# A change to a kernel

A Trainium2 kernel in Tile. Each change is traced through the code before it is run; then its result is given, and at the end why.

## The inputs

From the reference program:

~~~python
D_MODEL = 1024
BATCH = 1
SEQ = 256
DEPTH = 2
MEM_LEN = 256
POOL_WIDTH = 512
POOL_GROUPS = 4
POOL_WINDOWS = (2, 4, 8, 16)
POOL_GROUP_DIM = POOL_WIDTH // POOL_GROUPS
SGU_WIDTH = 512
SGU_GROUPS = 4
SGU_GROUP_DIM = SGU_WIDTH // SGU_GROUPS
CHUNK = 128
IN_COLS = POOL_WIDTH + 2 * SGU_WIDTH + 2 * D_MODEL
XATTN_HEADS = 4
XATTN_HEAD_DIM = D_MODEL // XATTN_HEADS
D_FF = 2816
N_EXPERTS = 8
TOP_K = 2
D_FF_EXPERT = 3584
N_DENSE = (DEPTH + 1) // 2
N_MOE = DEPTH // 2
EPS = 1e-6
kernel_name = "hybrid_pool_sgu_xattn_moe_trunk"
_drawn_inputs = setup_inputs
def setup_inputs(seed: int = 0) -> dict:
    key = jax.random.key(seed)
    ks = jax.random.split(key, 32)
    f32 = jnp.float32
    def nrm(k, shape, scale):
        return jax.random.normal(k, shape, f32) * scale
    def gain(k, shape):
        return 1.0 + 0.02 * jax.random.normal(k, shape, f32)
    return {
        "x": nrm(ks[0], (BATCH, SEQ, D_MODEL), 1.0),
        "mem": nrm(ks[1], (BATCH, MEM_LEN, D_MODEL), 1.0),
        "norm_mem": gain(ks[2], (D_MODEL,)),
        "norm_mix": gain(ks[3], (DEPTH, D_MODEL)),
        "w_in": nrm(ks[4], (DEPTH, D_MODEL, IN_COLS), D_MODEL ** -0.5),
        "pool_mix": nrm(ks[5], (DEPTH, POOL_GROUPS, POOL_GROUP_DIM, POOL_GROUP_DIM), POOL_GROUP_DIM ** -0.5),
        "pool_scale": 1.0 + 0.1 * jax.random.normal(ks[6], (DEPTH, POOL_WIDTH), f32),
        "sgu_ln_g": gain(ks[7], (DEPTH, SGU_WIDTH)),
        "sgu_ln_b": nrm(ks[8], (DEPTH, SGU_WIDTH), 0.02),
        "w_spatial": nrm(ks[9], (DEPTH, SGU_GROUPS, CHUNK, CHUNK), CHUNK ** -0.5),
        "b_spatial": 1.0 + 0.1 * jax.random.normal(ks[10], (DEPTH, SGU_GROUPS, CHUNK), f32),
        "w_branch_a": nrm(ks[11], (DEPTH, POOL_WIDTH, D_MODEL), POOL_WIDTH ** -0.5),
        "w_branch_b": nrm(ks[12], (DEPTH, SGU_WIDTH, D_MODEL), SGU_WIDTH ** -0.5),
        "w_out": nrm(ks[13], (DEPTH, D_MODEL, D_MODEL), D_MODEL ** -0.5),
        "norm_xattn": gain(ks[14], (DEPTH, D_MODEL)),
        "w_xq": nrm(ks[15], (DEPTH, D_MODEL, D_MODEL), D_MODEL ** -0.5),
        "w_xkv": nrm(ks[16], (DEPTH, D_MODEL, 2 * D_MODEL), D_MODEL ** -0.5),
        "w_xo": nrm(ks[17], (DEPTH, D_MODEL, D_MODEL), D_MODEL ** -0.5),
        "norm_ffn": gain(ks[18], (DEPTH, D_MODEL)),
        "w_ff_gu": nrm(ks[19], (N_DENSE, D_MODEL, 2 * D_FF), D_MODEL ** -0.5),
        "w_ff_down": nrm(ks[20], (N_DENSE, D_FF, D_MODEL), D_FF ** -0.5),
        "w_router": nrm(ks[21], (N_MOE, D_MODEL, N_EXPERTS), D_MODEL ** -0.5),
        "w_moe_gu": nrm(ks[22], (N_MOE, N_EXPERTS, D_MODEL, 2 * D_FF_EXPERT), D_MODEL ** -0.5),
        "w_moe_down": nrm(ks[23], (N_MOE, N_EXPERTS, D_FF_EXPERT, D_MODEL), D_FF_EXPERT ** -0.5),
        "norm_final": gain(ks[24], (D_MODEL,)),
    }
def setup_inputs(seed=0):
    import zlib
    import numpy as np
    out = dict(_drawn_inputs(seed))
    spreads = {}
    factors = {'norm_mem': 4.905,
     'sgu_ln_g': 4.553,
     'sgu_ln_b': 4.648,
     'norm_xattn': 8.0,
     'norm_final': 8.166,
     'norm_ffn': 2.996}
    for name, (base, spread) in spreads.items():
        noise = np.random.default_rng([zlib.crc32(name.encode()), seed]).standard_normal(out[name].shape)
        drawn = base * np.exp(spread * noise) if base else spread * noise
        out[name] = __import__('jax').numpy.asarray(drawn.astype(out[name].dtype))
    for name, factor in factors.items():
        out[name] = (out[name] * factor).astype(out[name].dtype)
    return out
~~~

## The kernel

This version passes the check below.

~~~python
from contextlib import ExitStack
import numpy as np
import concourse.bass as bass
import concourse.tile as tile
from concourse import mybir
from concourse.bass import ds
from concourse._compat import with_exitstack
F32 = mybir.dt.float32
F32R = mybir.dt.float32r
I32 = mybir.dt.int32
U32 = mybir.dt.uint32
AF = mybir.ActivationFunctionType
ALU = mybir.AluOpType
AX = mybir.AxisListType
PSUM = bass.MemoryType.PSUM
D = 1024
T = 256
NT = 2
KB = 8
DEPTH = 2
HEADS = 4
D_FF = 2816
NE = 8
D_FE = 3584
EPS = 1e-6
WINDOWS = (2, 4, 8, 16)
BIG = 4096.0
NJ = D_FF // 256
EJ = D_FE // 512
EC = 6 * EJ
C_B0 = 0
C_B1 = C_B0 + 512
C_OFF = C_B1 + 512
C_TRI = C_OFF + 64
C_IOTA = C_TRI + 128
C_END = C_IOTA + 128
S_WSP = 0
S_MIX = 512
S_END = 1024
V_SCALE = 0
V_BSP = 4
V_END = 8
WEIGHT_BUFS = {"raw": 8, "whi": 7, "wlo": 7}
ACT_BUFS = {"w4": 5, "w2": 9, "r8": 4, "sel": 2}
class Trunk:
    def __init__(self, ctx, tc, a, out):
        self.tc, self.nc, self.a, self.out = tc, tc.nc, a, out
        ep = ctx.enter_context
        self.cp = ep(tc.tile_pool(name="const", bufs=1))
        self.wp = Slots(ep(tc.tile_pool(name="weights", bufs=1)), WEIGHT_BUFS)
        self.ap = Slots(ep(tc.tile_pool(name="act", bufs=1)), ACT_BUFS)
        self.sp = ep(tc.tile_pool(name="small", bufs=4))
        self.pp = ep(tc.tile_pool(name="psum", bufs=8, space=PSUM))
        self.cst = self.cp.tile([128, C_END], F32, name="cst")
        self.x = [self.cp.tile([128, D], F32, name=f"x{t}") for t in range(NT)]
        self.nhalf = self.cp.tile([128, 1], F32, name="nhalf")
        self.ident = self.cp.tile([128, 128], F32, name="ident")
        self.scl = self.cp.tile([128, DEPTH * V_END], F32, name="scl")
        self.mem_r = [self.cp.tile([128, 1], F32, name=f"mem_r{t}") for t in range(NT)]
    def bank(self):
        return self.pp.tile([128, 512], F32, name="bank", tag="bank")
    def small(self, n, dt=F32):
        return self.sp.tile([128, n], dt, name=f"small{n}", tag=f"small{n}{dt}")
    def weights(self, src):
        nc = self.nc
        raw = self.wp.tile([128, 2048], F32, name="raw", tag="raw")
        nc.sync.dma_start(raw, src)
        res = []
        for h in range(2):
            r = raw[:, h * 1024:(h + 1) * 1024]
            hi = self.wp.tile([128, 2, 512], F32R, name="whi")
            lo = self.wp.tile([128, 2, 512], F32R, name="wlo")
            nc.scalar.activation(hi.rearrange("p a b -> p (a b)"), r, AF.Copy)
            nc.vector.tensor_tensor(lo.rearrange("p a b -> p (a b)"), r,
                                    hi.rearrange("p a b -> p (a b)").bitcast(F32),
                                    op=ALU.subtract)
            res.append((hi, lo))
        return res
    def mm3(self, ps, a, w, start, stop):
        mm = self.nc.tensor.matmul
        mm(ps, a[0], w[0], start=start, stop=False)
        mm(ps, a[0], w[1], start=False, stop=False)
        mm(ps, a[1], w[0], start=False, stop=stop)
    def split(self, hi, lo, src):
        self.nc.scalar.activation(hi, src, AF.Copy)
        self.nc.vector.tensor_tensor(lo, src, hi.bitcast(F32), op=ALU.subtract)
    def chunks(self, w, idx):
        res = []
        for i in idx:
            res += self.weights(w[i])
        return res
    def accumulate(self, ps, lhs, halves, k0=0, first=True, last=True):
        n = 2 * len(halves)
        for j in range(n):
            hi, lo = halves[j // 2]
            self.mm3(ps, lhs(k0 + j), (hi[:, j % 2], lo[:, j % 2]), first and j == 0, last and j == n - 1)
        return ps
    def block(self, lhs, w, i, nchunk, halves=()):
        halves = list(halves)
        def one(t):
            if not halves:
                halves.extend(self.chunks(w, range(i * nchunk, (i + 1) * nchunk)))
            return self.accumulate(self.bank(), lhs[t], halves)
        return [lambda: one(0), lambda: one(1)]
    def rstd(self, ms, r=None):
        v = self.small(1)
        self.nc.vector.tensor_scalar_add(v, ms, EPS)
        r = self.small(1) if r is None else r
        self.nc.gpsimd.tensor_tensor(r, v, self.nhalf, op=ALU.pow)
        return r
    def gain(self, pool, row):
        g = pool.tile([128, D], F32, name="gain", tag="w4")
        self.nc.sync.dma_start(g, bass.AP(tensor=row.tensor, offset=row.offset,
                                          ap=[[0, 128], [1, D]]))
        return g
    def rms(self, pool, x, g):
        nc = self.nc
        hn = pool.tile([128, D], F32, name="hn", tag="w4")
        ms = self.small(1)
        nc.scalar.activation(hn, x, AF.Square, scale=1.0 / 32.0, accum_out=ms)
        r = self.rstd(ms)
        nc.vector.scalar_tensor_tensor(hn, x, r, g, op0=ALU.mult, op1=ALU.mult)
        return hn
    def new_t(self, pool, tag="r8"):
        v = pool.tile([128, 2, KB, 128], F32R, name="tsplit", tag=tag)
        return v[:, 0], v[:, 1]
    def transpose_half(self, src, q, dst, scale=None):
        ps = self.bank()
        for i in range(4):
            k = 4 * q + i
            self.nc.tensor.transpose(ps[:, i * 128:(i + 1) * 128], src[:, k * 128:(k + 1) * 128], self.ident)
        h = dst[0][:, 4 * q:4 * q + 4].rearrange("p a b -> p (a b)")
        l = dst[1][:, 4 * q:4 * q + 4].rearrange("p a b -> p (a b)")
        if scale is None:
            self.split(h, l, ps)
        else:
            self.nc.scalar.activation(h, ps, AF.Copy, scale=scale)
            self.nc.vector.scalar_tensor_tensor(l, ps, scale, h.bitcast(F32), op0=ALU.mult, op1=ALU.subtract)
    def transposed(self, pool, src, tag="r8"):
        dst = self.new_t(pool, tag)
        for q in range(2):
            self.transpose_half(src, q, dst)
        return self.by_block(*dst)
    @staticmethod
    def by_block(hi, lo):
        return lambda k: (hi[:, k], lo[:, k])
    @staticmethod
    def by_cols(hi, lo, t):
        return lambda k: (hi[:, k, t * 128:(t + 1) * 128], lo[:, k, t * 128:(t + 1) * 128])
    def residual(self, ps, t, n):
        xs = self.x[t][:, n * 512:(n + 1) * 512]
        self.nc.vector.tensor_tensor(xs, xs, ps, op=ALU.add)
    def mixer_params(self, l):
        nc, a, P = self.nc, self.a, self.ap
        prm = P.tile([128, S_END], F32, name="prm", tag="w4")
        nc.sync.dma_start(prm, a["prm"][l])
        lnp = P.tile([128, 2, 512], F32, name="lnp", tag="w4")
        row = a["ln"][l]
        nc.sync.dma_start(lnp.rearrange("p a b -> p (a b)"),
                          bass.AP(tensor=row.tensor, offset=row.offset, ap=[[0, 128], [1, 1024]]))
        wsp = P.tile([128, 4, 128], F32, name="wsp", tag="w2")
        nc.gpsimd.affine_select(wsp, prm[:, S_WSP:S_WSP + 512].rearrange("p (g t) -> p g t", g=4),
                                pattern=[[0, 4], [1, 128]], compare_op=ALU.is_ge, fill=0.0,
                                base=0, channel_multiplier=-1)
        return prm, lnp, wsp
    def mixer(self, l, h, prm, lnp, wsp):
        nc, a, P = self.nc, self.a, self.ap
        w = a["w_in"][l]
        c = self.cst
        def act(ps, func, name, scale=1.0):
            s = P.tile([128, 512], F32, name=name, tag="w2")
            nc.scalar.activation(s, ps, func, scale=scale)
            return s
        p = [act(f(), AF.Copy, "p") for f in self.block(h, w, 0, 2)]
        ga = [[act(f(), AF.Tanh, "gate", 0.5) for f in self.block(h, w, 3, 2)]]
        pooled = []
        for q in range(2):
            ps = self.bank()
            for i in range(2):
                g = 2 * q + i
                cs = slice(g * 128, (g + 1) * 128)
                o = i * 256
                nc.tensor.matmul(ps[:, o:o + 128], p[0][:, cs],
                                 c[:, C_B0 + g * 128:C_B0 + (g + 1) * 128], start=True, stop=True)
                nc.tensor.matmul(ps[:, o + 128:o + 256], p[1][:, cs],
                                 c[:, C_B1 + g * 128:C_B1 + (g + 1) * 128], start=True, stop=False)
                nc.tensor.matmul(ps[:, o + 128:o + 144], p[0][:, cs],
                                 c[:, C_OFF + g * 16:C_OFF + (g + 1) * 16], start=False, stop=True)
            pooled.append(act(ps, AF.Copy, "pooled"))
        ga.append([act(f(), AF.Tanh, "gate", 0.5) for f in self.block(h, w, 4, 2)])
        asp = P.tile([128, 2, 4, T], F32R, name="asp", tag="r8")
        for q in range(2):
            ps = self.bank()
            for i in range(2):
                g = 2 * q + i
                nc.tensor.matmul(ps[:, i * 256:(i + 1) * 256],
                                 prm[:, S_MIX + g * 128:S_MIX + (g + 1) * 128],
                                 pooled[q][:, i * 256:(i + 1) * 256], start=True, stop=True)
            for i in range(2):
                g = 2 * q + i
                sc = self.scl[:, V_END * l + V_SCALE + g:V_END * l + V_SCALE + g + 1]
                pi = ps[:, i * 256:(i + 1) * 256]
                nc.scalar.activation(asp[:, 0, g], pi, AF.Copy, scale=sc)
                nc.vector.scalar_tensor_tensor(asp[:, 1, g], pi, sc, asp[:, 0, g].bitcast(F32),
                                               op0=ALU.mult, op1=ALU.subtract)
        us = [act(f(), AF.Gelu_apprx_tanh, "u") for f in self.block(h, w, 1, 2)]
        m = [P.tile([128, D], F32, name="m", tag="w4") for _ in range(NT)]
        av = [self.by_cols(asp[:, 0], asp[:, 1], t) for t in range(NT)]
        for n in range(2):
            for t, f in enumerate(self.block(av, a["w_branch_a"][l], n, 1)):
                nc.vector.scalar_tensor_tensor(m[t][:, n * 512:(n + 1) * 512], ga[n][t], 1.0, f(),
                                               op0=ALU.add, op1=ALU.mult)
        vn = []
        for f in self.block(h, w, 2, 2):
            v = act(f(), AF.Gelu_apprx_tanh, "vn")
            st = self.small(6)
            nc.vector.bn_stats(st, v)
            mv = self.small(2)
            nc.vector.bn_aggr(mv, st)
            r = self.rstd(mv[:, 1:2])
            nc.vector.tensor_scalar(v, v, mv[:, 0:1], r, op0=ALU.subtract, op1=ALU.mult)
            nc.vector.tensor_tensor(v, v, lnp[:, 0], op=ALU.mult)
            nc.vector.tensor_tensor(v, v, lnp[:, 1], op=ALU.add)
            vn.append(v)
        gb = [[act(f(), AF.Tanh, "gate", 0.5) for f in self.block(h, w, 5, 2)]]
        for t in range(NT):
            ps = self.bank()
            for g in range(4):
                cs = slice(g * 128, (g + 1) * 128)
                nc.tensor.matmul(ps[:, cs], wsp[:, g], vn[t][:, cs], start=True, stop=True)
            for g in range(4):
                cs = slice(g * 128, (g + 1) * 128)
                nc.vector.scalar_tensor_tensor(us[t][:, cs], ps[:, cs],
                                               self.scl[:, V_END * l + V_BSP + g:V_END * l + V_BSP + g + 1], us[t][:, cs],
                                               op0=ALU.add, op1=ALU.mult)
        last = self.block(h, w, 6, 2)
        gb.append([act(last[0](), AF.Tanh, "gate", 0.5)])
        ssp = P.tile([128, 2, 4, T], F32R, name="ssp", tag="r8")
        for t in range(NT):
            ps = self.bank()
            for g in range(4):
                cs = slice(g * 128, (g + 1) * 128)
                nc.tensor.transpose(ps[:, cs], us[t][:, cs], self.ident)
            tcs = slice(t * 128, (t + 1) * 128)
            self.split(ssp[:, 0, :, tcs], ssp[:, 1, :, tcs], ps.rearrange("p (a b) -> p a b", a=4))
        gb[1].append(act(last[1](), AF.Tanh, "gate", 0.5))
        sv = [self.by_cols(ssp[:, 0], ssp[:, 1], t) for t in range(NT)]
        mt = []
        def turn(t, q):
            if q == 0:
                mt.append(self.new_t(P))
            self.transpose_half(m[t], q, mt[t], 0.5)
        for n in range(2):
            for t, f in enumerate(self.block(sv, a["w_branch_b"][l], n, 1)):
                ps = f()
                if n == 1:
                    turn(t, 0)
                nc.vector.scalar_tensor_tensor(gb[n][t], gb[n][t], 1.0, ps, op0=ALU.add, op1=ALU.mult)
                ms = m[t][:, n * 512:(n + 1) * 512]
                nc.vector.tensor_tensor(ms, ms, gb[n][t], op=ALU.add)
        out = self.out_proj(mt, a["w_out"][l])
        out(0, 0)
        turn(0, 1)
        out(1, 0)
        turn(1, 1)
        out(0, 1)
        out(1, 1)
    def out_proj(self, lhs, w):
        halves, ys = {}, {}
        def out(t, kh):
            for n in range(2):
                if (kh, n) not in halves:
                    halves[kh, n] = self.weights(w[2 * kh + n])
                if kh == 0:
                    ys[t, n] = self.bank()
                self.accumulate(ys[t, n], self.by_block(*lhs[t]), halves[kh, n], 4 * kh, kh == 0, kh == 1)
                if kh == 1:
                    self.residual(ys[t, n], t, n)
        return out
    def to_fp32_transposed(self, ps, dst, scale):
        s = self.ap.tile([128, 512], F32, name="td", tag="w2")
        self.nc.scalar.activation(s, ps, AF.Copy, scale=scale)
        pt = self.bank()
        for i in range(4):
            self.nc.tensor.transpose(pt[:, i * 128:(i + 1) * 128], s[:, i * 128:(i + 1) * 128], self.ident)
        self.nc.vector.tensor_copy(dst, pt.rearrange("p (a b) -> p a b", a=4))
    def keys(self, l, n, halves=()):
        def one(t, f):
            ps = f()
            if (n, t) == (0, 0):
                self.kt = self.wp.tile([128, KB, 256], F32, name="kt", tag="raw")
            self.to_fp32_transposed(ps, self.kt[:, 4 * n:4 * n + 4, t * 128:(t + 1) * 128], self.mem_r[t])
        fs = self.block(self.mem_t, self.a["w_xkv"][l], n, 2, halves)
        return [lambda: one(0, fs[0]), lambda: one(1, fs[1])]
    def values(self, l, n):
        def one(t, f):
            ps = f()
            if (n, t) == (0, 0):
                self.v = self.wp.tile([128, NT, D], F32, name="v", tag="raw")
            self.nc.scalar.activation(self.v[:, t, n * 512:(n + 1) * 512], ps, AF.Copy, scale=self.mem_r[t])
        fs = self.block(self.mem_t, self.a["w_xkv"][l], 2 + n, 2)
        return [lambda: one(0, fs[0]), lambda: one(1, fs[1])]
    def attend(self, q, hp, ot):
        nc, P = self.nc, self.ap
        s = P.tile([128, 512], F32, name="td", tag="w2")
        nc.scalar.activation(s, q, AF.Copy)
        yield
        pt = self.bank()
        for i in range(4):
            nc.tensor.transpose(pt[:, i * 128:(i + 1) * 128], s[:, i * 128:(i + 1) * 128], self.ident)
        qt = P.tile([128, 4, 128], F32, name="qt", tag="w2")
        nc.vector.tensor_copy(qt, pt.rearrange("p (a b) -> p a b", a=4))
        yield
        sc = self.bank()
        for i in range(2):
            for b in range(2):
                nc.tensor.matmul(sc[:, i * 256:(i + 1) * 256], qt[:, 2 * i + b],
                                 self.kt[:, 4 * hp + 2 * i + b], start=b == 0, stop=b == 1)
        mx = self.small(2)
        nc.vector.tensor_reduce(mx, sc.rearrange("p (i m) -> p i m", i=2), axis=AX.X, op=ALU.max)
        nm = self.small(2)
        nc.vector.tensor_scalar_mul(nm, mx, -1.0 / 16.0)
        pr = P.tile([128, 512], F32, name="pr", tag="w2")
        sm = self.small(2)
        for i in range(2):
            nc.scalar.activation(pr[:, i * 256:(i + 1) * 256], sc[:, i * 256:(i + 1) * 256], AF.Exp,
                                 bias=nm[:, i:i + 1], scale=1.0 / 16.0, accum_out=sm[:, i:i + 1])
        rc = self.small(2)
        nc.vector.reciprocal(rc, sm)
        for i in range(2):
            nc.vector.tensor_scalar_mul(pr[:, i * 256:(i + 1) * 256], pr[:, i * 256:(i + 1) * 256],
                                        rc[:, i:i + 1])
        yield
        pt = self.bank()
        for i in range(4):
            nc.tensor.transpose(pt[:, i * 128:(i + 1) * 128], pr[:, i * 128:(i + 1) * 128], self.ident)
        prt = P.tile([128, 4, 128], F32, name="prt", tag="w2")
        nc.vector.tensor_copy(prt, pt.rearrange("p (a b) -> p a b", a=4))
        yield
        po = self.bank()
        for i in range(2):
            for b in range(2):
                o = (2 * i + b) * 128
                for mb in range(2):
                    nc.tensor.matmul(po[:, o:o + 128], self.v[:, mb, hp * 512 + o:hp * 512 + o + 128],
                                     prt[:, 2 * i + mb], start=mb == 0, stop=mb == 1)
        self.split(ot[0][:, 4 * hp:4 * hp + 4].rearrange("p a b -> p (a b)"),
                   ot[1][:, 4 * hp:4 * hp + 4].rearrange("p a b -> p (a b)"), po)
        yield
    def attention(self, l, h, fill):
        a, P = self.a, self.ap
        fill = list(fill)
        ots = [None, None]
        ch = {}
        def start(hp, t, f):
            ps = f()
            if ots[t] is None:
                ots[t] = self.new_t(P)
            ch[hp, t] = self.attend(ps, hp, ots[t])
            next(ch[hp, t])
        def step(*which):
            for c in which:
                next(ch[c])
        def filler():
            if fill:
                fill.pop(0)()
        q0 = self.block(h, a["w_xq"][l], 0, 2)
        q1 = self.block(h, a["w_xq"][l], 1, 2)
        out = self.out_proj(ots, a["w_xo"][l])
        start(0, 0, q0[0])
        start(0, 1, q0[1])
        step((0, 0))
        start(1, 0, q1[0])
        step((0, 0), (0, 1))
        start(1, 1, q1[1])
        step((0, 1), (0, 0), (1, 0))
        filler()
        step((0, 1), (1, 0), (1, 1))
        filler()
        while len(fill) > 1:
            filler()
        step((0, 0), (1, 1))
        filler()
        step((0, 1), (1, 0))
        out(0, 0)
        step((1, 1))
        out(1, 0)
        step((1, 0), (1, 1))
        out(0, 1)
        return lambda: out(1, 1)
    def gate(self, pool, g, u, n):
        s = pool.tile([128, n * 128], F32, name="sg", tag="w2")
        self.nc.scalar.activation(s, g, AF.Silu)
        self.nc.vector.tensor_tensor(s, s, u, op=ALU.mult)
        return s
    def turn(self, pool, s, n):
        ps = self.bank()
        for i in range(n):
            self.nc.tensor.transpose(ps[:, i * 128:(i + 1) * 128], s[:, i * 128:(i + 1) * 128], self.ident)
        hi = pool.tile([128, n, 128], F32R, name="hghi", tag="w2")
        lo = pool.tile([128, n, 128], F32R, name="hglo", tag="w2")
        self.split(hi.rearrange("p a b -> p (a b)"), lo.rearrange("p a b -> p (a b)"), ps[:, :n * 128])
        return hi, lo
    def dense_ffn(self, l, h):
        a, P = self.a, self.ap
        y = [[self.bank() for _ in range(2)] for _ in range(NT)]
        def down(j, hg):
            halves = self.weights(a["w_ff_down"][l // 2][j])
            for t in range(NT):
                for i, (hi, lo) in enumerate(halves):
                    for n in range(2):
                        self.mm3(y[t][n], (hg[t][0][:, i], hg[t][1][:, i]), (hi[:, n], lo[:, n]),
                                 j == 0 and i == 0, j == NJ - 1 and i == 1)
                if j == NJ - 1:
                    for n in range(2):
                        self.residual(y[t][n], t, n)
        prev = None
        for j in range(NJ):
            sg = []
            for f in self.block(h, a["w_ff_gu"][l // 2], j, 2):
                ps = f()
                sg.append(self.gate(P, ps[:, :256], ps[:, 256:], 2))
            if prev is not None:
                down(j - 1, prev)
            prev = [self.turn(P, s, 2) for s in sg]
        down(NJ - 1, prev)
    def moe(self, l, last):
        nc, tc, a, P = self.nc, self.tc, self.a, self.ap
        li = l // 2
        c = self.cst
        w_moe = a["w_moe"][li]
        tri = c[:, C_TRI:C_TRI + 128]
        iota = c[:, C_IOTA:C_IOTA + 128]
        wr = P.tile([128, KB * NE], F32, name="wr")
        nc.sync.dma_start(wr, a["w_router"][li])
        ones = P.tile([128, 128], F32, name="ones")
        nc.vector.memset(ones, 1.0)
        g = self.gain(P, a["norm_ffn"][l])
        xs = [P.tile([128, D], F32, name="xs", tag="w4") for _ in range(NT)]
        htd = [P.tile([128, 2, D], F32R, name="htd", tag="r8") for _ in range(NT)]
        rs = [None, None]
        def scaled(t):
            for n in range(2):
                cs = slice(n * 512, (n + 1) * 512)
                nc.vector.tensor_tensor(xs[t][:, cs], self.x[t][:, cs], g[:, cs], op=ALU.mult)
            ms = self.small(1)
            nc.scalar.activation(htd[t][:, 0], self.x[t], AF.Square, scale=1.0 / 32.0, accum_out=ms)
            rs[t] = self.rstd(ms, P.tile([128, 1], F32, name=f"rs{t}"))
            nc.scalar.activation(htd[t][:, 0], xs[t], AF.Copy, scale=rs[t])
        scaled(0)
        last()
        scaled(1)
        lg = P.tile([128, NT, NE], F32, name="lg")
        for t in range(NT):
            ht = P.tile([128, KB, 128], F32, name="ht", tag="w4")
            for q in range(2):
                ps = self.bank()
                for i in range(4):
                    k = 4 * q + i
                    nc.tensor.transpose(ps[:, i * 128:(i + 1) * 128], xs[t][:, k * 128:(k + 1) * 128], self.ident)
                hq = ht[:, 4 * q:4 * q + 4].rearrange("p a b -> p (a b)")
                if q == 0:
                    nc.scalar.activation(hq, ps, AF.Copy)
                else:
                    nc.vector.tensor_copy(hq, ps)
            ps = self.bank()
            for k in range(KB):
                nc.tensor.matmul(ps[:, :NE], ht[:, k], wr[:, k * NE:(k + 1) * NE], start=k == 0, stop=k == KB - 1)
            nc.vector.tensor_scalar_mul(lg[:, t], ps[:, :NE], rs[t])
        mx = P.tile([128, NT, NE], F32, name="mx")
        ix = P.tile([128, NT, NE], U32, name="ix")
        for t in range(NT):
            nc.vector.max(mx[:, t], lg[:, t])
            nc.vector.max_index(ix[:, t], mx[:, t], lg[:, t])
        fx = P.tile([128, NT, NE], F32, name="fx")
        nc.vector.tensor_copy(fx, ix)
        oh = P.tile([128, NT, 2, NE], F32, name="oh")
        nc.vector.tensor_tensor(oh, iota[:, None, None, :NE].to_broadcast([128, NT, 2, NE]),
                                fx[:, :, 0:2, None].to_broadcast([128, NT, 2, NE]), op=ALU.is_equal)
        mask = P.tile([128, NT, NE], F32, name="mask")
        nc.vector.tensor_tensor(mask, oh[:, :, 0], oh[:, :, 1], op=ALU.add)
        ps = self.bank()
        nc.tensor.matmul(ps[:, 0:NE], tri, mask[:, 0], start=True, stop=True)
        nc.tensor.matmul(ps[:, NE:2 * NE], tri, mask[:, 1], start=True, stop=False)
        nc.tensor.matmul(ps[:, NE:2 * NE], ones, mask[:, 0], start=False, stop=True)
        nc.tensor.matmul(ps[:, 2 * NE:3 * NE], ones, mask[:, 0], start=True, stop=False)
        nc.tensor.matmul(ps[:, 2 * NE:3 * NE], ones, mask[:, 1], start=False, stop=True)
        pos = P.tile([128, NT, NE], F32, name="pos")
        nc.vector.tensor_scalar(pos, mask, -BIG, BIG, op0=ALU.mult, op1=ALU.add)
        nc.vector.tensor_tensor(pos, pos, ps[:, :NT * NE].rearrange("p (t e) -> p t e", t=NT), op=ALU.add)
        for t in range(NT):
            nc.vector.scalar_tensor_tensor(htd[t][:, 1], xs[t], rs[t], htd[t][:, 0].bitcast(F32),
                                           op0=ALU.mult, op1=ALU.subtract)
        most = self.small(1)
        nc.vector.tensor_reduce(most, ps[:, 2 * NE:3 * NE], axis=AX.X, op=ALU.max)
        count = P.tile([128, 1], I32, name="count")
        nc.vector.tensor_copy(count, most)
        gt = P.tile([128, NT, 2], F32, name="gt")
        nc.vector.tensor_tensor(gt, mx[:, :, 0:2], mx[:, :, 0:1].to_broadcast([128, NT, 2]), op=ALU.subtract)
        nc.scalar.activation(gt, gt, AF.Exp)
        sm = self.small(NT)
        nc.vector.tensor_reduce(sm, gt, axis=AX.X, op=ALU.add)
        nc.vector.reciprocal(sm, sm)
        nc.vector.tensor_tensor(gt, gt, sm[:, :, None].to_broadcast([128, NT, 2]), op=ALU.mult)
        nc.vector.tensor_tensor(oh, oh, gt[:, :, :, None].to_broadcast([128, NT, 2, NE]), op=ALU.mult)
        comb = P.tile([128, NT, NE], F32, name="comb")
        nc.vector.tensor_tensor(comb, oh[:, :, 0], oh[:, :, 1], op=ALU.add)
        def choose(pcol):
            sel = []
            for t in range(NT):
                s = P.tile([128, 128], F32R, name="sel")
                nc.vector.tensor_scalar(s, iota, pcol[t], None, op0=ALU.is_equal)
                sel.append(s)
            return sel
        def slots(sel, ccol):
            ps = self.bank()
            st = P.tile([128, T], F32R, name="selt", tag="w2")
            for t in range(NT):
                nc.tensor.transpose(ps[:, t * 128:(t + 1) * 128], sel[t].bitcast(F32), self.ident)
            for t in range(NT):
                nc.tensor.matmul(ps[:, 256:257], sel[t].bitcast(F32), ccol[t], start=t == 0, stop=t == 1)
            nc.vector.tensor_copy(st, ps[:, :T])
            cs = self.small(1)
            nc.vector.tensor_copy(cs, ps[:, 256:257])
            return st, cs
        def gather(sel):
            xg = P.tile([128, 2, KB, 128], F32R, name="xg", tag="r8")
            for v in range(2):
                for q in range(2):
                    ps = self.bank()
                    for i in range(4):
                        k = 4 * q + i
                        for t in range(NT):
                            nc.tensor.matmul(ps[:, i * 128:(i + 1) * 128], htd[t][:, v, k * 128:(k + 1) * 128],
                                             sel[t], start=t == 0, stop=t == 1)
                    dst = xg[:, v, 4 * q:4 * q + 4].rearrange("p a b -> p (a b)")
                    if v == 0:
                        nc.scalar.activation(dst, ps, AF.Copy)
                    else:
                        nc.vector.tensor_copy(dst, ps)
            return self.by_block(xg[:, 0], xg[:, 1])
        def up(src, j, xg):
            g = self.accumulate(self.bank(), xg, self.weights(src(6 * j)) + self.weights(src(6 * j + 1)))
            u = self.accumulate(self.bank(), xg, self.weights(src(6 * j + 2)) + self.weights(src(6 * j + 3)))
            return self.gate(P, g, u, 4)
        def down(src, j, hg, y):
            halves = self.weights(src(6 * j + 4)) + self.weights(src(6 * j + 5))
            for i, (hi, lo) in enumerate(halves):
                for n in range(2):
                    self.mm3(y[n], (hg[0][:, i], hg[1][:, i]), (hi[:, n], lo[:, n]),
                             j == 0 and i == 0, j == EJ - 1 and i == 3)
        def scatter(y, st, cs):
            ys = []
            for n in range(2):
                hi = P.tile([128, 512], F32R, name="yhi", tag="w2")
                lo = P.tile([128, 512], F32R, name="ylo", tag="w2")
                nc.scalar.activation(hi, y[n], AF.Copy, scale=cs)
                nc.vector.scalar_tensor_tensor(lo, y[n], cs, hi.bitcast(F32), op0=ALU.mult, op1=ALU.subtract)
                ys.append((hi, lo))
            for t in range(NT):
                for n in range(2):
                    ps = self.bank()
                    for v in range(2):
                        nc.tensor.matmul(ps, st[:, t * 128:(t + 1) * 128], ys[n][v], start=v == 0, stop=v == 1)
                    self.residual(ps, t, n)
        def prepare(e):
            sel = choose([pos[:, t, e:e + 1] for t in range(NT)])
            return (gather(sel), *slots(sel, [comb[:, t, e:e + 1] for t in range(NT)]))
        cur = prepare(0)
        late = []
        for e in range(NE):
            xg, st, cs = cur
            src = lambda i, e=e: w_moe[e * EC + i]
            y = None
            for j in range(EJ):
                sg = up(src, j, xg)
                for f in late:
                    f()
                hg = self.turn(P, sg, 4)
                if j == 0:
                    y = [self.bank() for _ in range(2)]
                if j == 4 and e + 1 < NE:
                    cur = prepare(e + 1)
                late = [lambda src=src, j=j, hg=hg, y=y: down(src, j, hg, y)]
            late.append(lambda y=y, st=st, cs=cs: scatter(y, st, cs))
        for f in late:
            f()
        n = nc.values_load(count[0:1, 0:1], min_val=0, max_val=T)
        with tc.If(n > 128):
            with tc.For_i(0, NE, 1) as e:
                pc, cc = [], []
                for t in range(NT):
                    p1 = self.small(1)
                    nc.vector.tensor_copy(p1, pos[:, t, ds(e, 1)])
                    nc.vector.tensor_scalar_add(p1, p1, -128.0)
                    c1 = self.small(1)
                    nc.vector.tensor_copy(c1, comb[:, t, ds(e, 1)])
                    pc.append(p1)
                    cc.append(c1)
                sel = choose(pc)
                st, cs = slots(sel, cc)
                xg = gather(sel)
                y = [self.bank() for _ in range(2)]
                src = lambda i: w_moe[ds(e * EC + i, 1)].rearrange("a p c -> p (a c)")
                for j in range(EJ):
                    down(src, j, self.turn(P, up(src, j, xg), 4), y)
                scatter(y, st, cs)
    def run(self):
        nc = self.nc
        nc.vector.memset(self.nhalf, -0.5)
        self.layers()
        g = self.gain(self.ap, self.a["norm_final"])
        for t in range(NT):
            y = self.rms(self.ap, self.x[t], g)
            nc.sync.dma_start(self.out[t * 128:(t + 1) * 128], y)
    def load(self):
        nc, a, P = self.nc, self.a, self.ap
        nc.sync.dma_start(self.ident, a["ident"])
        g = self.gain(P, a["norm_mem"])
        ms = [P.tile([128, D], F32, name="mem", tag="w4") for _ in range(NT)]
        nc.sync.dma_start(ms[0], a["mem"][:128])
        w = a["w_xkv"][0]
        halves = self.weights(w[0])
        nc.sync.dma_start(ms[1], a["mem"][128:])
        halves += self.weights(w[1])
        self.mem_t = []
        for t in range(NT):
            hn = P.tile([128, D], F32, name="hn", tag="w4")
            nc.vector.tensor_tensor(hn, ms[t], g, op=ALU.mult)
            self.mem_t.append(self.transposed(self.wp, hn, "raw"))
            v = self.small(1)
            nc.scalar.activation(ms[t], ms[t], AF.Square, scale=1.0 / 32.0, accum_out=v)
            self.rstd(v, self.mem_r[t])
        for t in range(NT):
            nc.sync.dma_start(self.x[t], a["x"][t * 128:(t + 1) * 128])
        return halves
    def normed(self, row, fill):
        g = self.gain(self.ap, row)
        hn = [self.rms(self.ap, x, g) for x in self.x]
        res = []
        for t in range(NT):
            if fill:
                fill[t]()
            res.append(self.transposed(self.ap, hn[t]))
        return res
    def layers(self):
        nc, a = self.nc, self.a
        halves = self.load()
        k = {(l, n): self.keys(l, n) for l in range(DEPTH) for n in range(2)}
        v = {(l, n): self.values(l, n) for l in range(DEPTH) for n in range(2)}
        k[0, 0] = self.keys(0, 0, halves)
        h = self.normed(a["norm_mix"][0], k[0, 0])
        nc.sync.dma_start(self.cst, a["cst"])
        nc.sync.dma_start(self.scl, a["scl"])
        self.mixer(0, h, *self.mixer_params(0))
        h = self.normed(a["norm_xattn"][0], k[0, 1])
        self.attention(0, h, v[0, 0] + v[0, 1])()
        h = self.normed(a["norm_ffn"][0], k[1, 0])
        self.dense_ffn(0, h)
        h = self.normed(a["norm_mix"][1], k[1, 1])
        self.mixer(1, h, *self.mixer_params(1))
        h = self.normed(a["norm_xattn"][1], v[1, 0])
        self.moe(1, self.attention(1, h, v[1, 1]))
class Slots:
    def __init__(self, pool, bufs):
        self.pool, self.bufs = pool, bufs
    def tile(self, shape, dt, name=None, tag=None):
        return self.pool.tile(shape, dt, name=name, tag=tag or name, bufs=self.bufs.get(tag or name, 1))
@with_exitstack
def trunk_kernel(ctx: ExitStack, tc: tile.TileContext, a, out: bass.AP):
    Trunk(ctx, tc, a, out).run()
def _moving(w):
    k, n = w.shape
    return w.reshape(k // 512, 4, 128, n // 512, 512).transpose(3, 0, 2, 1, 4).reshape(-1, 128, 2048)
def _moving_k(w):
    k, n = w.shape
    return w.reshape(k // 512, 4, 128, n // 512, 512).transpose(0, 3, 2, 1, 4).reshape(-1, 128, 2048)
def _rows(w):
    return w.reshape(w.shape[0] // 256, 2, 128, D).transpose(0, 2, 1, 3).reshape(-1, 128, 2048)
def _constants():
    c = np.zeros((128, C_END), np.float32)
    t = np.arange(T)
    for g, w in enumerate(WINDOWS):
        lag = t[None, :] - t[:, None]
        band = np.where((lag >= 0) & (lag < w), np.float32(1.0) / np.minimum(t + 1, w).astype(np.float32)[None, :],
                        np.float32(0.0))
        band = (band - np.eye(T)).astype(np.float32)
        c[:, C_B0 + g * 128:C_B0 + (g + 1) * 128] = band[:128, :128]
        c[:, C_B1 + g * 128:C_B1 + (g + 1) * 128] = band[128:, 128:]
        c[:, C_OFF + g * 16:C_OFF + (g + 1) * 16] = band[:128, 128:144]
    c[:, C_TRI:C_TRI + 128] = np.triu(np.ones((128, 128)), 1)
    c[:, C_IOTA:C_IOTA + 128] = np.arange(128)
    return c
def _layout(i):
    i = {k: np.asarray(v) for k, v in i.items()}
    r = {"x": i["x"][0], "mem": i["mem"][0], "cst": _constants(),
         "ident": np.eye(128, dtype=np.float32)}
    for n in ("norm_mem", "norm_final"):
        r[n] = i[n]
    for n in ("norm_mix", "norm_xattn", "norm_ffn"):
        r[n] = i[n]
    for n in ("w_in", "w_branch_a", "w_branch_b", "w_xq", "w_xkv"):
        r[n] = np.stack([_moving(w) for w in i[n]])
    for n in ("w_out", "w_xo"):
        r[n] = np.stack([_moving_k(w) for w in i[n]])
    r["w_ff_gu"] = np.stack([_moving(w.reshape(D, 2, NJ, 256).transpose(0, 2, 1, 3).reshape(D, -1))
                             for w in i["w_ff_gu"]])
    r["w_ff_down"] = np.stack([_rows(w) for w in i["w_ff_down"]])
    moe = []
    for gu, dn in zip(i["w_moe_gu"], i["w_moe_down"]):
        m = np.empty((NE, EJ, 6, 128, 2048), gu.dtype)
        for e in range(NE):
            m[e, :, 0:2] = _moving(gu[e][:, :D_FE]).reshape(EJ, 2, 128, 2048)
            m[e, :, 2:4] = _moving(gu[e][:, D_FE:]).reshape(EJ, 2, 128, 2048)
            m[e, :, 4:6] = _rows(dn[e]).reshape(EJ, 2, 128, 2048)
        moe.append(m.reshape(NE * EC, 128, 2048))
    r["w_moe"] = np.stack(moe)
    r["w_router"] = np.stack([w.reshape(KB, 128, NE).transpose(1, 0, 2).reshape(128, KB * NE) for w in i["w_router"]])
    r["ln"] = np.stack([i["sgu_ln_g"], i["sgu_ln_b"]], axis=1).reshape(DEPTH, 1024)
    prm = np.empty((DEPTH, 128, S_END), np.float32)
    prm[:, :, S_WSP:S_WSP + 512] = i["w_spatial"].transpose(0, 3, 1, 2).reshape(DEPTH, 128, 512)
    prm[:, :, S_MIX:S_MIX + 512] = i["pool_mix"].transpose(0, 2, 1, 3).reshape(DEPTH, 128, 512)
    r["prm"] = prm
    scl = np.empty((128, DEPTH, V_END), np.float32)
    scl[:, :, V_SCALE:V_SCALE + 4] = i["pool_scale"].reshape(DEPTH, 4, 128).transpose(2, 0, 1)
    scl[:, :, V_BSP:V_BSP + 4] = i["b_spatial"].transpose(2, 0, 1)
    r["scl"] = scl.reshape(128, DEPTH * V_END)
    return {k: np.ascontiguousarray(v) for k, v in r.items()}
def kernel(**inputs):
    import concourse.bacc as bacc
    from concourse.bass_utils import run_bass_kernel_spmd
    nc = bacc.Bacc("TRN2", target_bir_lowering=False, num_devices=1)
    arrays, aps = {}, {}
    for name, arr in _layout(inputs).items():
        arrays[f"in_{name}"] = arr
        aps[name] = nc.dram_tensor(f"in_{name}", arr.shape, mybir.dt.from_np(arr.dtype), kind="ExternalInput").ap()
    out = nc.dram_tensor("out", (T, D), F32, kind="ExternalOutput").ap()
    with tile.TileContext(nc) as tc:
        trunk_kernel(tc, aps, out)
    r = run_bass_kernel_spmd(nc, [arrays], core_ids=[0])
    return r.results[0]["out"].reshape(1, T, D)
~~~

## The check

Each version is built for the chip and then run in the instruction-level simulator with its race detector on. The run must end, and the outputs must be finite and agree with the reference within bounds. A version can fail by a data race, a semaphore race, a deadlock, NaN or inf, wrong values, a read of memory that it has not written, or a refusal by the build. The simulator fills memory that was never written with NaN and refuses most reads of bytes that still belong to an earlier tile. Tile gives a tile its slot at its first write; tiles of one tag take their slots in the order in which the code first writes them, while other ready work may be reordered; a deadlock over slots is found when the kernel is built.

## Change 1, to the kernel above

~~~diff
--- before.py
+++ after.py
@@ -37,11 +37,12 @@
 S_WSP = 0
 S_MIX = 512
 S_END = 1024
+S_LN = S_END
 V_SCALE = 0
 V_BSP = 4
 V_END = 8
-WEIGHT_BUFS = {"raw": 8, "whi": 7, "wlo": 7}
-ACT_BUFS = {"w4": 5, "w2": 9, "r8": 4, "sel": 2}
+WEIGHT_BUFS = {"raw": 9, "whi": 7, "wlo": 7}
+ACT_BUFS = {"w4": 3, "w2": 9, "r8": 4, "sel": 2}
 class Trunk:
     def __init__(self, ctx, tc, a, out):
         self.tc, self.nc, self.a, self.out = tc, tc.nc, a, out
@@ -152,18 +153,17 @@
         self.nc.vector.tensor_tensor(xs, xs, ps, op=ALU.add)
     def mixer_params(self, l):
         nc, a, P = self.nc, self.a, self.ap
-        prm = P.tile([128, S_END], F32, name="prm", tag="w4")
-        nc.sync.dma_start(prm, a["prm"][l])
-        lnp = P.tile([128, 2, 512], F32, name="lnp", tag="w4")
+        prm = self.wp.tile([128, 2048], F32, name="prm", tag="raw")
+        nc.sync.dma_start(prm[:, :S_END], a["prm"][l])
         row = a["ln"][l]
-        nc.sync.dma_start(lnp.rearrange("p a b -> p (a b)"),
+        nc.sync.dma_start(prm[:, S_END:],
                           bass.AP(tensor=row.tensor, offset=row.offset, ap=[[0, 128], [1, 1024]]))
         wsp = P.tile([128, 4, 128], F32, name="wsp", tag="w2")
         nc.gpsimd.affine_select(wsp, prm[:, S_WSP:S_WSP + 512].rearrange("p (g t) -> p g t", g=4),
                                 pattern=[[0, 4], [1, 128]], compare_op=ALU.is_ge, fill=0.0,
                                 base=0, channel_multiplier=-1)
-        return prm, lnp, wsp
-    def mixer(self, l, h, prm, lnp, wsp):
+        return prm, wsp
+    def mixer(self, l, h, m, prm, wsp):
         nc, a, P = self.nc, self.a, self.ap
         w = a["w_in"][l]
         c = self.cst
@@ -204,7 +204,6 @@
                 nc.vector.scalar_tensor_tensor(asp[:, 1, g], pi, sc, asp[:, 0, g].bitcast(F32),
                                                op0=ALU.mult, op1=ALU.subtract)
         us = [act(f(), AF.Gelu_apprx_tanh, "u") for f in self.block(h, w, 1, 2)]
-        m = [P.tile([128, D], F32, name="m", tag="w4") for _ in range(NT)]
         av = [self.by_cols(asp[:, 0], asp[:, 1], t) for t in range(NT)]
         for n in range(2):
             for t, f in enumerate(self.block(av, a["w_branch_a"][l], n, 1)):
@@ -219,8 +218,8 @@
             nc.vector.bn_aggr(mv, st)
             r = self.rstd(mv[:, 1:2])
             nc.vector.tensor_scalar(v, v, mv[:, 0:1], r, op0=ALU.subtract, op1=ALU.mult)
-            nc.vector.tensor_tensor(v, v, lnp[:, 0], op=ALU.mult)
-            nc.vector.tensor_tensor(v, v, lnp[:, 1], op=ALU.add)
+            nc.vector.tensor_tensor(v, v, prm[:, S_LN:S_LN + 512], op=ALU.mult)
+            nc.vector.tensor_tensor(v, v, prm[:, S_LN + 512:S_LN + 1024], op=ALU.add)
             vn.append(v)
         gb = [[act(f(), AF.Tanh, "gate", 0.5) for f in self.block(h, w, 5, 2)]]
         for t in range(NT):
@@ -431,8 +430,11 @@
         w_moe = a["w_moe"][li]
         tri = c[:, C_TRI:C_TRI + 128]
         iota = c[:, C_IOTA:C_IOTA + 128]
-        wr = P.tile([128, KB * NE], F32, name="wr")
-        nc.sync.dma_start(wr, a["w_router"][li])
+        wr = P.tile([128, KB, NE], F32, name="wr")
+        nc.sync.dma_start(wr.rearrange("p k e -> p (k e)"), a["w_router"][li])
+        wrs = P.tile([128, KB, 2, NE], F32R, name="wrs")
+        nc.scalar.activation(wrs[:, :, 0], wr, AF.Copy)
+        nc.vector.tensor_tensor(wrs[:, :, 1], wr, wrs[:, :, 0].bitcast(F32), op=ALU.subtract)
         ones = P.tile([128, 128], F32, name="ones")
         nc.vector.memset(ones, 1.0)
         g = self.gain(P, a["norm_ffn"][l])
@@ -451,22 +453,25 @@
         last()
         scaled(1)
         lg = P.tile([128, NT, NE], F32, name="lg")
-        for t in range(NT):
-            ht = P.tile([128, KB, 128], F32, name="ht", tag="w4")
-            for q in range(2):
-                ps = self.bank()
-                for i in range(4):
-                    k = 4 * q + i
-                    nc.tensor.transpose(ps[:, i * 128:(i + 1) * 128], xs[t][:, k * 128:(k + 1) * 128], self.ident)
-                hq = ht[:, 4 * q:4 * q + 4].rearrange("p a b -> p (a b)")
-                if q == 0:
-                    nc.scalar.activation(hq, ps, AF.Copy)
-                else:
-                    nc.vector.tensor_copy(hq, ps)
+        def logits(t):
             ps = self.bank()
             for k in range(KB):
-                nc.tensor.matmul(ps[:, :NE], ht[:, k], wr[:, k * NE:(k + 1) * NE], start=k == 0, stop=k == KB - 1)
-            nc.vector.tensor_scalar_mul(lg[:, t], ps[:, :NE], rs[t])
+                for v in range(2):
+                    nc.tensor.matmul(ps[:, :2 * NE], hT[t](k)[v], wrs[:, k].rearrange("p v e -> p (v e)"),
+                                     start=k == 0 and v == 0, stop=k == KB - 1 and v == 1)
+            lo = self.small(NE)
+            nc.vector.tensor_scalar_mul(lo, ps[:, NE:2 * NE], rs[t])
+            nc.vector.scalar_tensor_tensor(lg[:, t], ps[:, :NE], rs[t], lo, op0=ALU.mult, op1=ALU.add)
+        w0 = self.weights(w_moe[0])
+        w1 = self.weights(w_moe[1])
+        gb = [self.bank() for _ in range(NT)]
+        hT = [self.transposed(P, xs[0])]
+        self.accumulate(gb[0], hT[0], w0, 0, True, False)
+        hT.append(self.transposed(P, xs[1]))
+        logits(0)
+        self.accumulate(gb[0], hT[0], w1, 4, False, True)
+        logits(1)
+        self.accumulate(gb[1], hT[1], w0 + w1)
         mx = P.tile([128, NT, NE], F32, name="mx")
         ix = P.tile([128, NT, NE], U32, name="ix")
         for t in range(NT):
@@ -539,8 +544,9 @@
                     else:
                         nc.vector.tensor_copy(dst, ps)
             return self.by_block(xg[:, 0], xg[:, 1])
-        def up(src, j, xg):
-            g = self.accumulate(self.bank(), xg, self.weights(src(6 * j)) + self.weights(src(6 * j + 1)))
+        def up(src, j, xg, g=None):
+            if g is None:
+                g = self.accumulate(self.bank(), xg, self.weights(src(6 * j)) + self.weights(src(6 * j + 1)))
             u = self.accumulate(self.bank(), xg, self.weights(src(6 * j + 2)) + self.weights(src(6 * j + 3)))
             return self.gate(P, g, u, 4)
         def down(src, j, hg, y):
@@ -566,14 +572,27 @@
         def prepare(e):
             sel = choose([pos[:, t, e:e + 1] for t in range(NT)])
             return (gather(sel), *slots(sel, [comb[:, t, e:e + 1] for t in range(NT)]))
-        cur = prepare(0)
+        gates = []
+        for t in range(NT):
+            hi = P.tile([128, 512], F32R, name="ghi", tag="w2")
+            lo = P.tile([128, 512], F32R, name="glo", tag="w2")
+            nc.scalar.activation(hi, gb[t], AF.Copy, scale=rs[t])
+            nc.vector.scalar_tensor_tensor(lo, gb[t], rs[t], hi.bitcast(F32), op0=ALU.mult, op1=ALU.subtract)
+            gates.append((hi, lo))
+        first = self.bank()
+        sel = choose([pos[:, t, 0:1] for t in range(NT)])
+        xg = gather(sel)
+        for t in range(NT):
+            for v in range(2):
+                nc.tensor.matmul(first, sel[t], gates[t][v], start=t == 0 and v == 0, stop=t == 1 and v == 1)
+        cur = (xg, *slots(sel, [comb[:, t, 0:1] for t in range(NT)]))
         late = []
         for e in range(NE):
             xg, st, cs = cur
             src = lambda i, e=e: w_moe[e * EC + i]
             y = None
             for j in range(EJ):
-                sg = up(src, j, xg)
+                sg = up(src, j, xg, first if (e, j) == (0, 0) else None)
                 for f in late:
                     f()
                 hg = self.turn(P, sg, 4)
@@ -617,7 +636,8 @@
         nc, a, P = self.nc, self.a, self.ap
         nc.sync.dma_start(self.ident, a["ident"])
         g = self.gain(P, a["norm_mem"])
-        ms = [P.tile([128, D], F32, name="mem", tag="w4") for _ in range(NT)]
+        mem = P.tile([128, NT, D], F32, name="mem", tag="r8")
+        ms = [mem[:, t] for t in range(NT)]
         nc.sync.dma_start(ms[0], a["mem"][:128])
         w = a["w_xkv"][0]
         halves = self.weights(w[0])
@@ -642,24 +662,24 @@
             if fill:
                 fill[t]()
             res.append(self.transposed(self.ap, hn[t]))
-        return res
+        return res, hn
     def layers(self):
         nc, a = self.nc, self.a
         halves = self.load()
         k = {(l, n): self.keys(l, n) for l in range(DEPTH) for n in range(2)}
         v = {(l, n): self.values(l, n) for l in range(DEPTH) for n in range(2)}
         k[0, 0] = self.keys(0, 0, halves)
-        h = self.normed(a["norm_mix"][0], k[0, 0])
+        h, m = self.normed(a["norm_mix"][0], k[0, 0])
         nc.sync.dma_start(self.cst, a["cst"])
         nc.sync.dma_start(self.scl, a["scl"])
-        self.mixer(0, h, *self.mixer_params(0))
-        h = self.normed(a["norm_xattn"][0], k[0, 1])
+        self.mixer(0, h, m, *self.mixer_params(0))
+        h, _ = self.normed(a["norm_xattn"][0], k[0, 1])
         self.attention(0, h, v[0, 0] + v[0, 1])()
-        h = self.normed(a["norm_ffn"][0], k[1, 0])
+        h, _ = self.normed(a["norm_ffn"][0], k[1, 0])
         self.dense_ffn(0, h)
-        h = self.normed(a["norm_mix"][1], k[1, 1])
-        self.mixer(1, h, *self.mixer_params(1))
-        h = self.normed(a["norm_xattn"][1], v[1, 0])
+        h, m = self.normed(a["norm_mix"][1], k[1, 1])
+        self.mixer(1, h, m, *self.mixer_params(1))
+        h, _ = self.normed(a["norm_xattn"][1], v[1, 0])
         self.moe(1, self.attention(1, h, v[1, 1]))
 class Slots:
     def __init__(self, pool, bufs):
~~~

### Trace

1. Hunks in diff order.
 - Constants: `S_LN = 1024`; tag `raw` goes from 8 to 9 slots of 8 KiB, tag `w4` from 5 to 3 slots of 4 KiB.
 - `mixer_params`: `prm` becomes [128, 2048] on tag `raw` and holds the old `lnp` in columns 1024..2047. `mixer` receives `m`, and the `m` allocation goes.
 - `moe` head: `wr` is 3-D, and `wrs` [128,8,2,8] F32R is new. `ht` is removed. New are `logits`, `w0`, `w1`, banks `gb`, and `hT` on `r8`.
 - `up` takes an optional `g`. The first gate tile is computed on all tokens and gathered by `sel` into `first`; `ghi`/`glo` use `w2`.
 - `load`: `mem` is one `r8` tile. `normed` also returns `hn`, which serves as `m`.

2. Does the space still fit? Bytes per partition:
 - `raw` 73728, `whi` 28672, `wlo` 28672: 131072.
 - `w4` 12288, `w2` 18432, `r8` 32768, `sel` 1024: 64512.
 - const: 5376 + 8192 + 32 + 512 + 64 + 64 = 14240.
 - small: tags of 1, 2, 6 and now 8 floats, 4 × 32 each: 512.
 - moe singles: 256 (`wr`) + 512 (`wrs`) + 512 (`ones`) + 64 (`rs0`, `rs1`) + 256 (`lg`, `mx`, `ix`, `fx`) + 128 (`oh`) + 128 (`mask`, `pos`) + 64 (`count`, `gt`) + 64 (`comb`) = 1984.
 
 The total is 212320. The Trainium skill's SBUF page gives 224 KiB less 16 KiB of scratch, so about 208 KiB, about 212,800; about 500 bytes remain. The old total was 211680. It fits, narrowly.

3. Can three `w4` slots deadlock? `load` writes `g`, hn0, hn1. In `normed` the new `g` can take the slot of the old one, freed by the second multiply, which needs only earlier DMAs on the sync queue. Then hn0 and hn1 can replace the pair freed by their transposes. In the mixer hn0 and hn1 live on as `m`, and nothing else there takes `w4`. The next `normed` takes `g` in the spare slot and waits for the last reads of `m` in `turn(t, 1)`, which come before it. `moe` writes `g`, xs0, xs1 and no longer `ht`. The final pass writes `g`, y, y, after moe's `g` and `xs` have had their last reads. Peak is three, and every waiter follows its releaser.

4. Is `m` overwritten while still needed as the normed input? `transposed(self.ap, hn[t])` reads it before the mixer; the first write is the branch-a `scalar_tensor_tensor(m[t][:, n * 512:...])`. That is an ordinary write-after-read inside one tile, which Tile orders. Both halves (n = 0, 1) are written before `turn` and the add read them.

5. `raw` in the layer 0 mixer: two for `mem_t`, one `kt`, one `prm`, five streaming. In attention 0 `v` joins and `prm` is gone. In layer 1 the old `v` is already free. `prm` is written by two DMAs into columns 0..1023 and 1024..2047. The reads `prm[:, S_LN:S_LN + 512]` and `S_LN + 512:S_LN + 1024` match gain and bias in the `ln` row. No unwritten byte is read.

6. `r8` (4 slots): `mem` takes one in `load`, freed after the second Square, which depends on nothing later. The mixer has h0, h1, `asp`, `ssp`, then two mt after `asp`, h0 or h1 fall free, as before. In `moe`: ots 2 plus `htd` 2; `hT[0]` replaces ots[0], `hT[1]` replaces ots[1], freed in `last()`, called earlier. `xg` for e = 0 needs an `hT` slot; both have their last reads in `logits(1)` and the `gb[1]` accumulate, earlier in the code. At e = 1 two `xg` and two `htd` make four.

7. `whi`/`wlo` (7): out(1,1) may still hold four; `w0` adds two, `w1` one, and the eighth waits for `last()`, which does not depend on `w0`. During gb[1] four are held, and three remain for prefetch. No cycle.

8. PSUM: `gb` holds two banks until `gates`; transposes, logits and the position matmul need a few more of the eight. `accumulate(gb[0], hT[0], w0, 0, True, False)` starts at k = 0..3 without stop, then `w1` with k0 = 4 covers k = 4..7 with start false. Could the interleaved group lose its sum? The transposes of xs1 and `logits(0)` use other banks, and `first_mm` clears only its own bank. gb[1] takes `w0 + w1` over k = 0..7 in one group.
 `first` starts only at t = 0, v = 0 and stops at t = 1, v = 1, its own bank. Alongside it gather and slots need at most a few banks; dense FFN already holds four and rotates the rest.

9. Values of the gate. `hT` is the transpose of x·g without the rms factor, so gb = (x·g)W; `gates` multiplies by `rs[t]` and splits. `sel[t]` one-hot as stationary then yields slot rows, equal to gathering first. Chunks 0 and 1 of `w_moe` are the two K halves of gate columns 0..511 of expert 0, the ones `up(src, 0, xg)` loaded. Only `(e, j) == (0, 0)` uses `first`; the overflow loop calls `up` with `g` None and keeps its own weights.

10. Router values. `wrs[:, k]` flattens to 16 contiguous columns: hi then lo. Over v the products hi·hi, lo·hi land in 0..7 and hi·lo, lo·lo in 8..15, so all four terms are present. `lg = ps[:, :NE]*rs + lo`, with `lo` already scaled. Could top-2 flip? The split sum is close to fp32, and the trunk uses three such terms throughout. The start flag at k = 0, v = 0 covers all 16 columns.

11. Operands: both sides of the new matmuls are F32R, produced by ACT and DVE writes to F32R tiles. The strided `wrs[:, :, 0].bitcast(F32)` keeps the element size, as the strided `ssp` split does. Each VectorE op has one PSUM tensor (`ps[:, :NE]` with SBUF `lo`; `gb[t]` with SBUF `hi`). The Trainium skill does not say anything of a smallest moving width for F32R; 16 columns is under the 512 limit.

12. `w2`: four gate tiles, `selt`, `sg`, `hghi`, `hglo` make eight of nine even if none is freed. `hT` is bound before `logits` is called; `sel` (2 slots) is last read in `slots`, before `prepare(1)`.

13. Weighing: no certain fault was met. The riskiest new access is the reuse of `hn` as `m` with three `w4` slots, closed by moe having lost `ht`; next are the about 500 spare bytes and router precision. A pass is forecast.

Verdict before the run: it passes the check (chance of passing: 86 in 100).

### Result

The version passed the check.

## Why change 1 passed

A near version deadlocked:

~~~text
DeadlockException: Deadlock detected!
Tile hn_106 (needed by I-107, InstTensorTensor from kernel.py::650) is waiting for a slot of tag 'w4' of pool 'act' (bufs=3); all of that tag's slots are held by gain_80, mem_82, mem_83.
If the tiles on a line above must be live at the same time, raise bufs= for their tag or give some of them another tag.
  line 759, in kernel: with tile.TileContext(nc) as tc:
~~~

From that version to this one:

~~~diff
--- before.py
+++ after.py
@@ -164,5 +164,5 @@
                                 base=0, channel_multiplier=-1)
         return prm, wsp
-    def mixer(self, l, h, prm, wsp):
+    def mixer(self, l, h, m, prm, wsp):
         nc, a, P = self.nc, self.a, self.ap
         w = a["w_in"][l]
@@ -205,6 +205,4 @@
                                                op0=ALU.mult, op1=ALU.subtract)
         us = [act(f(), AF.Gelu_apprx_tanh, "u") for f in self.block(h, w, 1, 2)]
-        m2 = self.wp.tile([128, NT, D], F32, name="m", tag="raw")
-        m = [m2[:, t] for t in range(NT)]
         av = [self.by_cols(asp[:, 0], asp[:, 1], t) for t in range(NT)]
         for n in range(2):
@@ -639,5 +637,6 @@
         nc.sync.dma_start(self.ident, a["ident"])
         g = self.gain(P, a["norm_mem"])
-        ms = [P.tile([128, D], F32, name="mem", tag="w4") for _ in range(NT)]
+        mem = P.tile([128, NT, D], F32, name="mem", tag="r8")
+        ms = [mem[:, t] for t in range(NT)]
         nc.sync.dma_start(ms[0], a["mem"][:128])
         w = a["w_xkv"][0]
@@ -664,5 +663,5 @@
                 fill[t]()
             res.append(self.transposed(self.ap, hn[t]))
-        return res
+        return res, hn
     def layers(self):
         nc, a = self.nc, self.a
@@ -671,15 +670,15 @@
         v = {(l, n): self.values(l, n) for l in range(DEPTH) for n in range(2)}
         k[0, 0] = self.keys(0, 0, halves)
-        h = self.normed(a["norm_mix"][0], k[0, 0])
+        h, m = self.normed(a["norm_mix"][0], k[0, 0])
         nc.sync.dma_start(self.cst, a["cst"])
         nc.sync.dma_start(self.scl, a["scl"])
-        self.mixer(0, h, *self.mixer_params(0))
-        h = self.normed(a["norm_xattn"][0], k[0, 1])
+        self.mixer(0, h, m, *self.mixer_params(0))
+        h, _ = self.normed(a["norm_xattn"][0], k[0, 1])
         self.attention(0, h, v[0, 0] + v[0, 1])()
-        h = self.normed(a["norm_ffn"][0], k[1, 0])
+        h, _ = self.normed(a["norm_ffn"][0], k[1, 0])
         self.dense_ffn(0, h)
-        h = self.normed(a["norm_mix"][1], k[1, 1])
-        self.mixer(1, h, *self.mixer_params(1))
-        h = self.normed(a["norm_xattn"][1], v[1, 0])
+        h, m = self.normed(a["norm_mix"][1], k[1, 1])
+        self.mixer(1, h, m, *self.mixer_params(1))
+        h, _ = self.normed(a["norm_xattn"][1], v[1, 0])
         self.moe(1, self.attention(1, h, v[1, 1]))
 class Slots:
~~~

The tightest place is tag `w4`, cut to three slots, in `load`. There `g` lives until the second multiply `nc.vector.tensor_tensor(hn, ms[t], g, op=ALU.mult)`, so `g` and the two `hn` tiles fill all three slots. What keeps this right is `mem = P.tile([128, NT, D], F32, name="mem", tag="r8")`, which puts both memory rows in one `r8` slot at a time when `r8` is otherwise unused.

The near version kept `mem` on `w4`. Its message lists the holders `gain_80`, `mem_82` and `mem_83`, with `hn_106` waiting. The gain is released only after both multiplies. The first `mem` is released after its Square, but `nc.scalar.activation(ms[t], ms[t], AF.Square, ...)` writes over `ms[t]` and so must follow the multiply that reads it. That multiply is the write waiting for a slot, so no holder can ever be released.

The rule comes from the message and the code: a tile's first write cannot wait for a slot whose release depends on that write. In the kernel before the change five `w4` slots held gain, two `mem` and two `hn` together. The build found the cycle, so no program of the near version reached a chip.

The trace in hindsight. The forecast was right. Step 3 decided it with "`load` writes `g`, hn0, hn1", helped by step 6, which finds `mem` a place on `r8`; neither step says that leaving `mem` on `w4` would block.

Step 6 is false, if read of both tiles, in "hT[0] replaces ots[0], hT[1] replaces ots[1], freed in `last()`": `ots[0]` has its last read in `out(0, 1)`, inside `attention`; only `ots[1]` ends in `last()`. Step 6 is also false in saying that both `hT` tiles have their last reads in `logits(1)` and the `gb[1]` accumulate: those read only `hT[1]`, and `hT[0]` has its last read before them, in `self.accumulate(gb[0], hT[0], w1, 4, False, True)`.

Step 13 is false in saying the reuse of `hn` as `m` is "closed by moe having lost `ht`": `mixer` first-writes no other `w4` tile, and that closes it. Losing `ht` was not needed for that: `ht` was first written after the last read of moe's `g`, so it could have taken that slot.

The space total of 212320 bytes recounts correctly. The pass settles, for the simulator, the 16-column F32R matmul and the router values.

To carry over. When a tag's slot count is cut, count the live tiles at every place that uses the tag, the start-up code included, and check whether a holder's last access, such as an in-place overwrite, must follow the very write that waits for the slot.
